# A change to a kernel

A Trainium2 kernel in raw Bass. Each change is traced through the code before it is run; then its result is given, and at the end why.

## The inputs

From the reference program:

~~~python
D_MODEL = 1024
BATCH = 1
SEQ = 512
DEPTH = 1
SB_HEADS = 8
SB_HEAD_DIM = 64
SB_WIDTH = SB_HEADS * SB_HEAD_DIM
Q_BLOCK = 128
CONV_WIDTH = D_MODEL // 2
CONV_K = 3
MEM_LEN = 256
MEM_HEADS = 4
MEM_HEAD_DIM = D_MODEL // MEM_HEADS
FFN_HIDDEN = -(-8 * D_MODEL // (3 * 256)) * 256
EPS = 1e-6
IN_SPLITS = (SB_WIDTH, SB_WIDTH, SB_WIDTH, CONV_WIDTH, CONV_WIDTH, CONV_WIDTH, D_MODEL, D_MODEL)
IN_WIDTH = sum(IN_SPLITS)
GRID_W = 64
CTX_LEN = 256
N_MIXERS = 2
N_MOD = 6
NORM_EPS = 1e-6
NA_HEADS = 16
NA_HEAD_DIM = D_MODEL // NA_HEADS
NA_WIN_H = 8
NA_WIN_W = 16
HY_FILTER_WIDTH = 64
HY_EMB_DIM = 33
HY_BANDS = (HY_EMB_DIM - 1) // 2
HY_SHORT_WIDTH = 3
HY_DECAY_TARGET = 1e-2
HY_SHORT_DECAY_PCT = 0.3
HY_LONG_DECAY_PCT = 1.5
D_FF = 2816
FFN_CONV_WIDTH = 3
_drawn_inputs = setup_inputs
def setup_inputs(seed=0):
    out = dict(first_inputs(seed))
    for name, value in second_inputs(seed + 1).items():
        if name != "x":
            out[name + "_2"] = value
    return out
def setup_inputs(seed=0):
    import zlib
    import numpy as np
    out = dict(_drawn_inputs(seed))
    spreads = {}
    factors = {'norm_mem_q': 8.0,
     'norm_mem_kv': 7.546,
     'l0_norm1_2': 8.0,
     'l0_na_q_gain_2': 8.0,
     'l0_na_k_gain_2': 8.0,
     'l0_na_rpb_2': 8.0,
     'l0_ffn_conv_b_2': 29.532,
     'l0_norm2_2': 7.713}
    for name, (base, spread) in spreads.items():
        noise = np.random.default_rng([zlib.crc32(name.encode()), seed]).standard_normal(out[name].shape)
        drawn = base * np.exp(spread * noise) if base else spread * noise
        out[name] = __import__('jax').numpy.asarray(drawn.astype(out[name].dtype))
    for name, factor in factors.items():
        out[name] = (out[name] * factor).astype(out[name].dtype)
    return out
~~~

## The kernel

This version passes the check below. Parts that the changes do not touch are left out, as marked.

~~~python
from contextlib import ExitStack
import numpy as np
import concourse.bass as bass
from concourse import mybir
F32 = mybir.dt.float32
F32R = mybir.dt.float32r
ACT = mybir.ActivationFunctionType
ALU = mybir.AluOpType
AX = mybir.AxisListType
P = 128
SEQ, MEM, CTX, D = 512, 256, 256, 1024
KT = D // P
TT = SEQ // P
SB_HEADS, SB_DIM = 8, 64
MEM_HEADS, MEM_DIM = 4, 256
# ... lines 16 to 20 left out
EPS = 1e-6
NEG = -1.0e30
C_IDENT, C_TRI, C_ONES, C_MASK, C_ONE, C_EPS, C_HEADS, C_WIN = 0, 128, 256, 384, 512, 513, 514, 516
C_ALL = C_WIN + 96
LAYERS = [("v", 2, 2048), ("qk", 4, 2048), ("gates", 8, 2048), ("conv_in", 4, 2048), ("conv_gate", 2, 2048),
# ... lines 26 to 35 left out
def layer_table():
    table, at = {}, 0
    for n, (name, units, size) in enumerate(LAYERS):
        after = LAYERS[n + 1][2] if n + 1 < len(LAYERS) else 0
# ... lines 40 to 53 left out
def each(eng, n, base, body):
# ... lines 55 to 82 left out
def program(nc, t, consts, out):
    tab = layer_table()
    n_units = sum(x[1] for x in tab.values())
    ctx = ExitStack()
    with ctx:
        base = 16512
        def place(name, off, shape, dt=F32):
            return nc.alloc_sbuf_tensor_at(name, shape, dt, offset=base + 4 * off)
        xT = place("xT", 0, [P, KT, SEQ])
# ... lines 92 to 98 left out
        vecA = place("vecA", 25704, [P, 112])
        vecB = place("vecB", 25816, [P, 120])
        small = place("small", 25936, [P, 432])
        G = 26368
        ident = cst[:, C_IDENT:C_IDENT + P]
        one = cst[:, C_ONE:C_ONE + 1]
        eps = cst[:, C_EPS:C_EPS + 1]
        r_ident, r_tri, r_ones, r_mask = (cstr[:, P * n:P * n + P] for n in range(4))
        std = small[:, 0:4]
        rstd = small[:, 4:8]
        sumsq = small[:, 8:16]
        std0 = small[:, 16:24]
        rstd0 = small[:, 24:32]
        nmax = small[:, 32:40]
        den = small[:, 40:48]
        rden = small[:, 48:56]
        V_MIX, V_MQ, V_MKV, V_FFN, V_FIN, V_N1, V_N2, V_CONV, V_C, V_CC, V_QG, V_KG, V_CB = \
            0, 8, 16, 24, 32, 40, 48, 56, 68, 76, 84, 85, 86
        NA_ROWS = 108
        V_BMOD, V_CW = 0, 48
        NB_ROWS = 114
        vcol = lambda n: vecA[:, n:n + 1]
        tb = [place("tb0", G + 9728, [P, 512]), place("tb1", G + 24064, [P, 512])]
# ... lines 122 to 127 stand in the diff
        rowsA = place("rowsA", G + 20480, [P, P])
        rowsB = place("rowsB", G + 20608, [P, P])
        junk = place("junk", 16384, [P, D])
        qk_hi = place("qk_hi", G + 0, [P, 8, SEQ], F32R)
        qk_lo = place("qk_lo", G + 4096, [P, 8, SEQ], F32R)
        v_hi = place("v_hi", G + 8192, [P, TT, 512], F32R)
        v_lo = place("v_lo", G + 10240, [P, TT, 512], F32R)
# ... lines 135 to 143 left out
        mn = place("mn", G + 8192, [P, 4, D])
        hm_hi = place("hm_hi", G + 2048, [P, KT, MEM], F32R)
        hm_lo = place("hm_lo", G + 6144, [P, KT, MEM], F32R)
        ctxT = place("ctxT", G + 24576, [P, KT, CTX])
        mc_junk = place("mc_junk", G + 6144, [P, D])
# ... lines 149 to 157 left out
        em = place("em", G + 20480, [P, 2, TT, MEM])
# ... lines 159 to 169 left out
        mod_acc = [place(f"mod_acc{b}", G + 11776 + 256 * b, [P, 256]) for b in range(2)]
        MOD_CHUNKS = 24
        MOD_STEPS = [(c, vec) for c in range(8) for vec in range(2)] + [(c, 0) for c in range(8, MOD_CHUNKS)]
        MOD_UNITS = [("up0", i) for i in range(2, FH)] + [("down0", i) for i in range(KT)] + \
            [("up1", i) for i in range(FH)] + [("down1", i) for i in range(5)]
        def mod_step_in(name, i):
            j = MOD_UNITS.index((name, i)) if (name, i) in MOD_UNITS else len(MOD_STEPS)
            return j if j < len(MOD_STEPS) else None
        def mod_columns_in(name, i):
            j = MOD_UNITS.index((name, i)) - 1 if (name, i) in MOD_UNITS else -1
            return j if j >= 0 else None
        silu_c = small[:, 56:72]
# ... lines 182 to 193 stand in the diff
        k_raw = place("k_raw", G + 12288, [P, KT, SEQ])
        k_lo = place("k_lo", G + 12288, [P, KT, SEQ], F32R)
# ... lines 196 to 217 stand in the diff
        gc = place("gc", G + 7688, [P, 2, SEQ])
        gf = place("gf", G + 8712, [P, 2, SEQ])
        out_rows = place("out_rows", G + 16384, [P, TT, D])
        v_scr = nc.dram_tensor("v_scr", (KT, P, SEQ + CTX), F32).ap()
        PITCH = 15 * 48
        TABLE = NA_HEADS * PITCH
# ... lines 224 to 226 left out
        ps = ctx.enter_context(nc.psum_tensor("ps", [P, 8, 512], F32))
        def bank(n, cols=512):
            return ps[:, n, 0:cols]
        def sem(name):
            return ctx.enter_context(nc.semaphore(name))
        w_dma = [sem(f"w_dma{s}") for s in range(2)]
        w_hi, w_lo, pe_done, evac = sem("w_hi"), sem("w_lo"), sem("pe_done"), sem("evac")
        cst_in, vec_in = sem("cst_in"), sem("vec_in")
        x_in = [sem(f"x_in{n}") for n in range(TT)]
        mc_in = [sem(f"mc_in{n}") for n in range(4)]
        cstr_done, vec_T, vec_sb = sem("cstr_done"), sem("vec_T"), sem("vec_sb")
        ss_x, std_x, rstd_x = sem("ss_x"), sem("std_x"), sem("rstd_x")
# ... lines 239 to 245 stand in the diff
        ybf_done, yb_hi_done = sem("ybf_done"), sem("yb_hi_done")
        vt_ps, vt_hi, vt_lo, vm_hi_done = sem("vt_ps"), sem("vt_hi"), sem("vt_lo"), sem("vm_hi_done")
        z_ps, z_abs, z_exp, z_ln, sp_done, sp_hi, sp_lo = (sem(n) for n in (
            "z_ps", "z_abs", "z_exp", "z_ln", "sp_done", "sp_hi", "sp_lo"))
        tri_ps, wt_done, wt_hi, wt_lo, pv_ps, o_hi_done, o_lo_done = (sem(n) for n in (
            "tri_ps", "wt_done", "wt_hi", "wt_lo", "pv_ps", "o_hi_done", "o_lo_done"))
        mc_ss, mc_std, mc_rstd, mc_scaled, mc_T, mc_hi, mc_lo = (sem(n) for n in (
            "mc_ss", "mc_std", "mc_rstd", "mc_scaled", "mc_T", "mc_hi", "mc_lo"))
        sig_done = sem("sig_done")
        br_step, mg_done, mg_hi = sem("br_step"), sem("mg_done"), sem("mg_hi")
        ms_ps, ms_max, ms_exp, ms_rden, ms_norm, mp_ps, mp_hi, mp_lo, mo_ps, mo_hi, mo_lo = (sem(n) for n in (
            "ms_ps", "ms_max", "ms_exp", "ms_rden", "ms_norm", "mp_ps", "mp_hi", "mp_lo", "mo_ps", "mo_hi", "mo_lo"))
        silu_done, af_done, a_hi_done = (sem(n) for n in ("silu_done", "af_done", "a_hi_done"))
        gate_scaled, up_scaled, r_ffn_done = sem("gate_scaled"), sem("up_scaled"), sem("r_ffn_done")
        silu_c_done, mod_mul, mod_step, mod_ps, mod_sb, mod_vec = (sem(n) for n in (
            "silu_c_done", "mod_mul", "mod_step", "mod_ps", "mod_sb", "mod_vec"))
        mod_in = [sem(f"mod_in{b}") for b in range(2)]
        rpb_zero, rpb_in, rpb_copy, rpb_out = sem("rpb_zero"), sem("rpb_in"), sem("rpb_copy"), sem("rpb_out")
        xfin, hc_t, hc_h, hc_l = sem("xfin"), sem("hc_t"), sem("hc_h"), sem("hc_l")
        v_spill = sem("v_spill")
        hn_sq, hn_ps, hn_sd, hn_rd, hn_x, hn_r, hn_t, hn_hi, hn_lo = (sem(n) for n in (
            "hn_sq", "hn_ps", "hn_sd", "hn_rd", "hn_x", "hn_r", "hn_t", "hn_hi", "hn_lo"))
        vw_done = sem("vw_done")
        vp_in = [sem(f"vp_in{b}") for b in range(2)]
        gb_in = [sem(f"gb_in{b}") for b in range(2)]
        bias_done = sem("bias_done")
        nv_ps, nv_hi, nv_lo = sem("nv_ps"), sem("nv_hi"), sem("nv_lo")
        ns_ps, ns_red, ns_max, ns_exp, ns_rden, ns_norm = (sem(n) for n in (
            "ns_ps", "ns_red", "ns_max", "ns_exp", "ns_rden", "ns_norm"))
        np_ps, np_h, np_l, no_ps, no_hi, no_lo = (sem(n) for n in ("np_ps", "np_h", "np_l", "no_ps", "no_hi", "no_lo"))
        gs_zero, gs_done, gc_step, gl_done, gf_done, ga_hi = (sem(n) for n in (
            "gs_zero", "gs_done", "gc_step", "gl_done", "gf_done", "ga_hi"))
        out_T, out_sb, out_dma = sem("out_T"), sem("out_sb"), sem("out_dma")
# ... lines 279 to 303 left out
        def head_tiles(job, m):
# ... lines 305 to 307 left out
            full, high, low = (job[x][:, 2 * j + m, :] for x in ("raw", "hi", "lo"))
# ... lines 309 to 439 left out
        def _(act):
# ... lines 441 to 446 left out
            def next_split(name, i, s, last):
                b, _, size, after = tab[name]
                if not last or after:
                    split_w(b + i + 1, 1 - s, after if last else size)
            def norm_std(n):
                act.wait_ge(stat_ps, n + 1)
                act.activation(std, bank(7)[:, 0:4], ACT.Sqrt, bias=eps, scale=1.0 / D).then_inc(std_done, 1)
# ... lines 454 to 479 left out
            for i in range(n):
# ... lines 481 to 483 left out
                for m in range(2):
                    act.activation(qk_hi[:, 2 * i + m, :], bank(2 * s + m), ACT.Copy,
                                   scale=SB_DIM ** -0.5 if i < 2 else 1.0).then_inc(split_hi, 1)
# ... lines 487 to 542 left out
            def mod_multiply(name, i):
                j = mod_step_in(name, i)
                if j is None:
                    return
                c, vec = MOD_STEPS[j]
                act.wait_ge(mod_in[c % 2], 16 * (c // 2 + 1))
                if j:
                    act.wait_ge(mod_step, 3 * j)
                for k in range(KT):
                    last = act.activation(mod_tmp[:, k, :], mod_raw[c % 2][:, k, :], ACT.Copy,
                                          scale=silu_c[:, 8 * vec + k:8 * vec + k + 1])
                last.then_inc(mod_mul, 1)
            def squares(name, per, after=None, walk=over):
                b, n, _, _ = tab[name]
                sq = squares_of[name]
                def body(i, s, last):
                    next_split(name, i, s, last)
                    mod_multiply(name, i)
                    act.wait_ge(evac, b + i + 1)
                    for m in range(per):
                        act.activation(sq[:, at(m if per == 2 else s, 1), :], xT[:, at(i * per + m), :],
                                       ACT.Square).then_inc(x_sq, 1)
                    if after:
                        after(i)
                walk(act, n, b, body)
# ... lines 568 to 590 left out
            def mem_q_high(i):
# ... lines 592 to 595 left out
                for m in range(2):
                    act.activation(qm_hi[i % 2][:, m, :], bank(2 * (u % 2) + m), ACT.Copy,
                                   scale=MEM_DIM ** -0.5).then_inc(split_hi, 1)
# ... lines 599 to 607 left out
            def mem_out(g):
                for m in range(2):
                    act.wait_ge(mo_ps, 2 * g + m + 1)
                    act.activation(h_hi[:, 2 * g + m, :], bank(6 + m), ACT.Copy).then_inc(mo_hi, 1)
# ... lines 612 to 620 left out
            act.activation(silu_c, vecA[:, V_C:V_C + 16], ACT.Silu).then_inc(silu_c_done, 1)
# ... lines 622 to 648 left out
            def x_squares(i):
                for m in range(2):
                    act.activation(sq[:, m, :], xT[:, 2 * i + m, :], ACT.Square).then_inc(x_sq, 1)
            def x_gain_high(i):
                for k in (2 * i, 2 * i + 1):
                    act.activation(xg_hi[:, k, :], xT[:, k, :], ACT.Copy, scale=vcol(V_FFN + k)).then_inc(hhi, 1)
            for i in range(4):
                split_ahead(o0 + i + 2)
                act.wait_ge(evac, o0 + i + 1)
# ... lines 658 to 663 left out
            norm_std(1)
            act.preload_act_table(ACT.Silu)
            def up(name, count):
                b, n, _, _ = tab[name]
                def body(i, s, last):
                    if count or i:
                        next_split(name, i, s, last)
                    mod_multiply(name, i)
# ... lines 672 to 674 left out
                    act.activation(a_hi[:, at(i), :], af[:, at(s), :], ACT.Copy).then_inc(a_hi_done, 1)
                each(act, n, b, body)
            act.wait_ge(silu_c_done, 1)
            up("up0", 0)
            b, n, _, _ = tab["down0"]
            for i in range(n):
                next_split("down0", i, (b + i) % 2, i == n - 1)
# ... lines 682 to 703 stand in the diff
                if src_c is not None:
                    act.activation(hsqc[:, :, :], src_c[:, 2 * j:2 * j + 2, :], ACT.Square).then_inc(hn_sq, 1)
            def head_norm(job):
                ctx_too = job["hi_c"] is not None
                act.wait_ge(hn_ps, job["unit"] + 1)
                act.activation(hn_std[:, 0:24 if ctx_too else 16], hstat(ctx_too),
                               ACT.Sqrt, bias=eps, scale=1.0 / NA_DIM).then_inc(hn_sd, 1)
                for m in range(3 if ctx_too else 2):
                    full, high, _ = head_tiles(job, m)
                    act.wait_ge(hn_t, job["round"] + m + 1)
                    act.activation(high, full, ACT.Copy).then_inc(hn_hi, 1)
            b, n, _, _ = tab["na_qkv"]
            for i in range(n):
                s = (b + i) % 2
                if i:
                    next_split("na_qkv", i, s, i == n - 1)
# ... lines 720 to 724 left out
                if i < 8:
                    act.wait_ge(evac, b + i + 1)
# ... lines 727 to 732 left out
            def na_v(buf, r, count):
                act.wait_ge(nv_ps, count)
                cols = 512 if r < 2 else 256
                act.activation(vt_h[buf][:, 4 * r:4 * r + cols // P, :].rearrange("p c n -> p (c n)"), bank(7, cols),
                               ACT.Copy).then_inc(nv_hi, 1)
            def na_out(a, half, count):
                act.wait_ge(no_ps, count)
                rows = slice(64 * half, 64 * half + 64)
                act.activation(q_hi[rows, at(a), :].rearrange("p o (r t c) -> p (o t) r c", t=4, c=16),
                               bank(6)[0:64, :].rearrange("p (t r c) -> p t r c", t=4, r=8), ACT.Copy).then_inc(no_hi, 1)
            def na_pair(a, buf, first=False, last=False):
                for st in range(8):
# ... lines 745 to 748 left out
                    act.activation(np_hi[:, st % 2, :], bank(4 + st % 2), ACT.Copy).then_inc(np_h, 1)
# ... lines 750 to 789 left out
        def _(dve):
# ... lines 791 to 795 left out
            def next_split(name, i, s, last):
                b, _, size, after = tab[name]
                if not last or after:
                    split_w(b + i + 1, 1 - s, after if last else size)
            def low(out, full, high):
                return v.tensor_tensor(out, full, high.bitcast(F32), ALU.subtract)
# ... lines 802 to 813 left out
            def norm_rstd(n):
                dve.wait_ge(std_done, n + 1)
                v.reciprocal(rstd, std).then_inc(rstd_done, 1)
            def norm_spread(n):
                dve.wait_ge(r_ps, n + 2)
# ... lines 819 to 862 left out
            for i in range(SB_HEADS):
# ... lines 864 to 869 left out
                v.tensor_copy(sig[:, :, i, :], ps[:, 2 * s:2 * s + 2, :]).then_inc(evac, 1)
# ... lines 871 to 874 left out
                low(qk_lo[rows, i // 2, :], bank(7)[rows, :], qk_hi[rows, i // 2, :]).then_inc(o_lo_done, 1)
# ... lines 876 to 880 left out
            for i in range(n):
# ... lines 882 to 887 left out
                v.tensor_tensor(c[:, 2:2 + SEQ], bank(2 * s + 1), usb[:, i % 2, :], ALU.mult).then_inc(evac, 1)
                dve.wait_ge(evac, b + i + 1)
                v.tensor_scalar(cv[:, i, :], c[:, 2:2 + SEQ], vcol(V_CONV + 8 + i), None, ALU.mult).then_inc(conv_step, 1)
                for tap in (1, 0):
                    dve.wait_ge(conv_step, 3 * i + 2 - tap)
                    v.scalar_tensor_tensor(cv[:, i, :], c[:, tap:tap + SEQ], vcol(V_CONV + 4 * tap + i), cv[:, i, :],
                                           ALU.mult, ALU.add).then_inc(conv_step, 1)
            dve.wait_ge(conv_step, 12)
            b, n, _, _ = tab["conv_gate"]
            for i in range(n):
                s = (b + i) % 2
                next_split("conv_gate", i, s, i == n - 1)
                dve.wait_ge(pe_done, b + i + 1)
                if i:
                    dve.wait_ge(evac, b + i)
# ... lines 903 to 908 left out
                last.then_inc(evac, 1)
            b, n, _, _ = tab["branch"]
            dve.wait_ge(sig_done, KT)
            for i in range(n):
                s = (b + i) % 2
                next_split("branch", i, s, i == n - 1)
                dve.wait_ge(pe_done, b + i + 1)
                if i:
                    dve.wait_ge(evac, b + i)
                for m in range(2):
                    j = 2 * i + m
                    v.tensor_tensor(mg[:, m, :], bank(2 * s + m), sig[:, 0, j, :], ALU.mult)
                    last = v.tensor_tensor(mt[:, m, :], bank(4 + 2 * s + m), sig[:, 1, j, :], ALU.mult)
                    last.then_inc(br_step, 1)
                for m in range(2):
                    j = 2 * i + m
                    dve.wait_ge(br_step, j + 1)
                    v.tensor_tensor(mg[:, m, :], mg[:, m, :], mt[:, m, :], ALU.add).then_inc(mg_done, 1)
                for m in range(2):
                    j = 2 * i + m
                    dve.wait_ge(mg_hi, j + 1)
                    last = low(h_lo[:, j, :], mg[:, m, :], h_hi[:, j, :])
                last.then_inc(evac, 1)
            def mod_sum(name, i):
                j = mod_step_in(name, i)
                if j is None:
                    return
                dve.wait_ge(mod_mul, j + 1)
                v.tensor_tensor(mod_tmp[:, 0:4, :], mod_tmp[:, 0:4, :], mod_tmp[:, 4:8, :], ALU.add).then_inc(mod_step, 1)
                dve.wait_ge(mod_step, 3 * j + 1)
                v.tensor_tensor(mod_tmp[:, 0:2, :], mod_tmp[:, 0:2, :], mod_tmp[:, 2:4, :], ALU.add).then_inc(mod_step, 1)
                dve.wait_ge(mod_step, 3 * j + 2)
# ... lines 941 to 958 stand in the diff
                def body(i, s, last):
                    next_split(name, i, s, last)
                    mod_sum(name, i)
                    dve.wait_ge(pe_done, b + i + 1)
                    for m in range(per):
                        x = xT[:, at(i * per + m), :]
                        y = ps[:, 2 * s + m:2 * s + m + 1, :]
                        if gate is None:
                            r = v.tensor_tensor(x, x, y, ALU.add)
                        else:
                            r = v.scalar_tensor_tensor(x, y, modv[:, at(i * per + (gate + m))], x, ALU.mult, ALU.add)
                    r.then_inc(evac, 1)
                    for m in range(0 if norm is None else per):
                        dve.wait_ge(x_sq, i * per + (KT * norm + m + 1))
                        dve.wait_ge(x_acc, i * per + ((KT + 1) * norm + m + 1))
                        v.tensor_tensor(sqacc[:, :], sqacc[:, :], sq[:, m if per == 2 else s, :], ALU.add).then_inc(x_acc, 1)
                    if after:
                        after(i)
                if norm is not None:
                    v.memset(sqacc[:, :], 0.0).then_inc(x_acc, 1)
                walk(dve, n, b, body)
            def mc_low(i):
                if i in (1, 2):
                    for k in range(4 * i - 4, 4 * i):
# ... lines 983 to 985 left out
                        v.tensor_copy(ctxT[:, k, :], ps[:, 4 + k % 4, 256:512]).then_inc(mc_lo, 1)
            dve.wait_ge(mc_std, 1)
            v.reciprocal(rstd0[:, 4:8], std0[:, 4:8]).then_inc(mc_rstd, 1)
            dve.wait_ge(mc_rstd, 1)
            for n in range(4):
                v.tensor_scalar(mn[:, n, :], mn[:, n, :], rstd0[:, 4 + n:5 + n], None, ALU.mult).then_inc(mc_scaled, 1)
            update("mix", 2, 0, after=mc_low)
            b, n, _, _ = tab["mem_k"]
            for i in range(n):
# ... lines 995 to 1006 left out
                last.then_inc(evac, 1)
            def mem_v_low(u, head):
                dve.wait_ge(vm_hi_done, head + 1)
                cols = slice(256 * head, 256 * head + 256)
                low(vm_lo[:, :, cols], vm_bank(u % 2), vm_hi[:, :, cols]).then_inc(evac, 1)
            def mem_q_low(i):
# ... lines 1013 to 1017 left out
                last.then_inc(evac, 1)
# ... lines 1019 to 1023 left out
            def mem_out(g):
                for m in range(2):
                    dve.wait_ge(mo_hi, 2 * g + m + 1)
                    low(h_lo[:, 2 * g + m, :], bank(6 + m), h_hi[:, 2 * g + m, :]).then_inc(mo_lo, 1)
# ... lines 1028 to 1076 left out
            def x_sums(i):
                for m in range(2):
                    dve.wait_ge(x_sq, KT + 2 * i + m + 1)
                    dve.wait_ge(x_acc, KT + 1 + 2 * i + m + 1)
                    v.tensor_tensor(sqacc[:, :], sqacc[:, :], sq[:, m, :], ALU.add).then_inc(x_acc, 1)
            def x_gain_low(i):
                for k in (2 * i, 2 * i + 1):
                    dve.wait_ge(hhi, 2 * KT + k + 1)
                    v.scalar_tensor_tensor(xg_lo[:, k, :], xT[:, k, :], vcol(V_FFN + k), xg_hi[:, k, :].bitcast(F32),
                                           ALU.mult, ALU.subtract).then_inc(hlo, 1)
            v.memset(sqacc[:, :], 0.0).then_inc(x_acc, 1)
            for i in range(4):
                dve.wait_ge(pe_done, o0 + i + 1)
# ... lines 1090 to 1092 left out
                last.then_inc(evac, 1)
# ... lines 1094 to 1101 left out
            norm_rstd(1)
            norm_spread(1)
            v.tensor_copy(r_ffn[:, :, :], ps[:, 6:7, :]).then_inc(r_ffn_done, 1)
            dve.wait_ge(r_ffn_done, 1)
            def up(name, count):
                b, n, _, _ = tab[name]
                def body(i, s, last):
                    if count or i:
                        next_split(name, i, s, last)
                    mod_sum(name, i)
                    dve.wait_ge(pe_done, b + i + 1)
                    v.tensor_tensor(sg[:, at(s), :], ps[:, 2 * s:2 * s + 1, :], r_ffn[:, :, :], ALU.mult).then_inc(gate_scaled, 1)
                    v.tensor_tensor(af[:, at(s), :], ps[:, 2 * s + 1:2 * s + 2, :], r_ffn[:, :, :], ALU.mult).then_inc(up_scaled, 1)
                    dve.wait_ge(up_scaled, count + i + 1)
                    dve.wait_ge(silu_done, count + i + 1)
                    v.tensor_tensor(af[:, at(s), :], af[:, at(s), :], sg[:, at(s), :], ALU.mult).then_inc(af_done, 1)
                    dve.wait_ge(a_hi_done, count + i + 1)
                    low(a_lo[:, at(i), :], af[:, at(s), :], a_hi[:, at(i), :]).then_inc(evac, 1)
                each(dve, n, b, body)
# ... lines 1121 to 1144 stand in the diff
                    v.scalar_tensor_tensor(h_lo[:, k, :], tb[k % 2][:, :], modv[:, shift + k:shift + k + 1],
                                           h_hi[:, k, :].bitcast(F32), ALU.add, ALU.subtract).then_inc(hlo, 1)
                for k in range(KT):
                    if k >= 2:
                        dve.wait_ge(hlo, KT * n + k - 1)
                    v.scalar_tensor_tensor(tb[k % 2][:, :], xT[:, k, :], gain[:, k:k + 1], bank(6),
                                           ALU.mult, ALU.mult).then_inc(ht, 1)
                    if k:
# ... lines 1153 to 1158 stand in the diff
                v.reciprocal(hn_rstd[:, 0:cols], hn_std[:, 0:cols]).then_inc(hn_rd, 1)
                gain = qgain if job["hi_c"] is None else vcol(V_KG)
                j = job["j"]
                dve.wait_ge(hn_rd, job["unit"] + 1)
                j, r, n = job["j"], job["round"], 3 if job["hi_c"] is not None else 2
                def expand(m):
                    v.tensor_copy(rexp[m % 2][:, :, :], hn_rstd[:, 8 * m:8 * m + 8].rearrange("p (h o) -> p h o", o=1)
                                  .to_broadcast([P, 8, 64])).then_inc(hn_x, 1)
                def apply(m):
# ... lines 1168 to 1175 left out
                    v.scalar_tensor_tensor(out, x, gain, y, ALU.mult, ALU.mult).then_inc(hn_t, 1)
                def lower(m):
                    full, high, lo = head_tiles(job, m)
                    dve.wait_ge(hn_hi, r + m + 1)
                    low(lo, full, high).then_inc(hn_lo, 1)
# ... lines 1181 to 1194 left out
            for i in range(n):
# ... lines 1196 to 1200 left out
                dve.wait_ge(pe_done, b + i + 1)
# ... lines 1202 to 1204 left out
                if i >= 8:
# ... lines 1206 to 1210 left out
                    v.tensor_copy(v_out[:, :, SEQ:SEQ + CTX], c_bank).then_inc(evac, 1)
                elif i < 4:
                    v.tensor_copy(k_raw[:, j:j + 2, :], x_banks)
                    v.tensor_copy(kc_raw[:, j:j + 2, :], c_bank).then_inc(evac, 1)
                else:
                    v.tensor_copy(q_raw[:, j:j + 2, :], x_banks).then_inc(evac, 1)
            def na_den_step(g, tau):
                dve.wait_ge(ns_exp, g + 1)
                v.reciprocal(na_rden[:, tau:tau + 1], na_den[:, tau:tau + 1]).then_inc(ns_rden, 1)
# ... lines 1220 to 1246 left out
            def na_max_step_in(a, st, b):
# ... lines 1248 to 1252 left out
                v.tensor_tensor_reduce(out=ps[:, tau, 0:256], in0=ps[:, tau, 0:256],
                                       in1=bias[b][:, (0, 1, 1, 2)[tau], :, :].rearrange("p i j -> p (i j)"),
                                       scale=1.0, scalar=-3.0e38, op0=ALU.add, op1=ALU.max,
# ... lines 1256 to 1282 left out
            def up_conv(name, count):
                b, n, _, _ = tab[name]
                def body(i, s, last, split=True):
# ... lines 1286 to 1291 left out
                    for tap in (1, 2):
                        dve.wait_ge(gc_step, 3 * i + (3 * count + tap))
                        v.scalar_tensor_tensor(c, g[:, :, tap:tap + SEQ], vecB[:, at(i + (V_CW + count + FT * tap))], c,
                                               ALU.mult, ALU.add).then_inc(gc_step, 1)
                    dve.wait_ge(gl_done, i + (count + 1))
                    v.tensor_tensor(gf[:, at(s), :], ps[:, 2 * s:2 * s + 1, :], gl[:, at(s), :], ALU.mult).then_inc(gf_done, 1)
                    dve.wait_ge(ga_hi, i + (count + 1))
                    low(a_lo[:, at(i), :], gf[:, at(s), :], an_hi[:, at(i), :]).then_inc(evac, 1)
# ... lines 1300 to 1308 left out
        def _(pe):
            mm = nc.tensor.matmul
# ... lines 1311 to 1314 left out
            def unit(u):
                pe.wait_ge(w_lo, u + 1)
                if not isinstance(u, int) or u >= 2:
                    pe.wait_ge(evac, u - 1)
            def pair_unit(u, s, x_h, x_l, cols=SEQ, arrive=None):
# ... lines 1320 to 1327 left out
                last.then_inc(pe_done, 1)
# ... lines 1329 to 1339 left out
            def down_layer(name, source, a_hi):
                b, n, _, _ = tab[name]
                def body(i, s, last, follow=False):
                    unit(b + i)
                    for k in range(FH):
                        if follow:
                            pe.wait_ge(evac, tab[source][0] + k + 1)
                        w = slice(128 * k, 128 * k + 128)
                        r = product(bank(2 * s), whi[s][:, w], wlo[s][:, w], a_hi[:, k, :], a_lo[:, k, :],
                                    k == 0, k == FH - 1)
                    r.then_inc(pe_done, 1)
                body(0, b % 2, False, follow=True)
                over(pe, n - 1, b + 1, lambda i, s, last: body(i + 1, s, last))
            def norm_stats(n, acc):
                pe.wait_ge(x_acc, acc)
                for q in range(TT):
                    last = mm(bank(7)[:, q:q + 1], (sqacc if n else sqacc_mix)[:, q * P:q * P + P], one, start=True, stop=True)
                last.then_inc(stat_ps, 1)
            def norm_spread(n):
                pe.wait_ge(rstd_done, n + 1)
                for q in range(TT):
                    last = nc.tensor.transpose(bank(6)[:, q * P:q * P + P], rstd[:, q:q + 1].to_broadcast([P, P]), ident)
                last.then_inc(r_ps, 1)
            def mod_columns(j):
                c, vec = MOD_STEPS[j]
                pe.wait_ge(mod_step, 3 * j + 3)
                for m in range(2):
                    o = 48 * vec + 2 * c + m
                    last = mm(bank(5)[:, o:o + 1], mod_acc[j % 2][:, m * P:m * P + P], one, start=True, stop=True)
                last.then_inc(mod_ps, 1)
            pe.wait_ge(cst_in, 16)
            for n in range(TT):
                pe.wait_ge(x_in[n], 16)
                for k in range(KT):
                    nc.tensor.transpose(bank(k)[:, n * P:n * P + P], xn[:, n, k * P:k * P + P], ident).then_inc(xT_ps, 1)
            pe.wait_ge(rstd_x, 1)
            pe.wait_ge(xT_dve, 4)
            for q in range(TT):
                last = nc.tensor.transpose(bank(6)[:, q * P:q * P + P], rstd0[:, q:q + 1].to_broadcast([P, P]), ident)
            last.then_inc(r_ps, 1)
            pe.wait_ge(xT_act, 4)
            pe.wait_ge(vec_in, 16 * 17)
            nc.tensor.transpose(bank(0)[:, 0:NA_ROWS], rowsA[0:NA_ROWS, :], ident[0:NA_ROWS, 0:NA_ROWS]).then_inc(vec_T, 1)
            nc.tensor.transpose(bank(1)[:, 0:NB_ROWS], rowsB[0:NB_ROWS, :], ident[0:NB_ROWS, 0:NB_ROWS]).then_inc(vec_T, 1)
            pe.wait_ge(vec_sb, 2)
            b, n, _, _ = tab["v"]
            for i in range(n):
                s = (b + i) % 2
                unit(b + i)
                for k in range(KT):
                    if i == 0:
                        pe.wait_ge(hlo, k + 1)
                    for q in range(TT):
                        tokens, w = slice(q * P, q * P + P), slice(256 * k, 256 * k + 256)
                        last = product(ps[:, 2 * s + q // 2, 256 * (q % 2):256 * (q % 2) + 256], h_hi[:, k, tokens], h_lo[:, k, tokens],
                                       whi[s][:, w], wlo[s][:, w], k == 0 and q % 2 == 0, k == KT - 1, skip_group_check=True)
                last.then_inc(pe_done, 1)
# ... lines 1397 to 1431 left out
            def beside(u, k0, k1, x_h=h_hi, x_l=h_lo):
# ... lines 1433 to 1439 left out
                if k1 == KT:
                    last.then_inc(pe_done, 1)
# ... lines 1442 to 1571 left out
            norm_spread(1)
# ... lines 1573 to 1579 left out
            def down_unit(name, source, i):
                u = tab[name][0] + i
                unit(u)
                for k in range(FH):
                    if i == 0:
                        pe.wait_ge(evac, tab[source][0] + k + 1)
                    if k == 5 and mod_columns_in(name, i) is not None:
                        mod_columns(mod_columns_in(name, i))
                    w = slice(128 * k, 128 * k + 128)
                    r = product(bank(2 * (u % 2)), whi[u % 2][:, w], wlo[u % 2][:, w], a_hi[:, k, :], a_lo[:, k, :], k == 0, k == FH - 1)
                r.then_inc(pe_done, 1)
            for i in range(2, n):
                up_unit("up0", i)
            for i in range(KT):
                down_unit("down0", "up0", i)
            for i in range(FH):
# ... lines 1596 to 1606 stand in the diff
                                       hc_hi[:, k, :], hc_lo[:, k, :], k == 0, k == KT - 1)
                return last
# ... lines 1609 to 1617 stand in the diff
                pairs_of = cst[:, C_HEADS:C_HEADS + 2]
                for m in range(2):
                    for q in range(TT):
                        last = mm(bank(6)[:, 8 * m + 2 * q:8 * m + 2 * q + 2], hsq[:, m, q * P:q * P + P], pairs_of,
                                  start=True, stop=True)
                for m in range(2 if ctx_too else 0):
                    for q in range(2):
                        last = mm(bank(6)[:, 16 + 4 * m + 2 * q:18 + 4 * m + 2 * q], hsqc[:, m, q * P:q * P + P], pairs_of,
                                  start=True, stop=True)
                last.then_inc(hn_ps, 1)
            def hn_sq_count(job):
                return 2 * (job["unit"] + 1) if job["unit"] < 4 else 8 + job["unit"] - 3
# ... lines 1630 to 1635 stand in the diff
                    pe.wait_ge(evac, tab["na_qkv"][0] + i)
                for q in range(TT):
                    last = nc.tensor.transpose(bank(head_bank(i, m))[:, q * P:q * P + P],
                                               rexp[m % 2][:, 2 * q:2 * q + 2, :].rearrange("p h n -> p (h n)"), ident)
                last.then_inc(hn_r, 1)
            b, n, _, _ = tab["na_qkv"]
            for i in range(n):
# ... lines 1643 to 1645 left out
                for k in range(KT):
                    if i == 0:
                        pe.wait_ge(hlo, 3 * KT + k + 1)
                    for m in range(2):
                        w = slice(256 * k + 128 * m, 256 * k + 128 * m + 128)
# ... lines 1651 to 1657 left out
                if i in (2, 3):
                    pe.wait_ge(hn_t, 3 * (i - 2) + 2)
                    last = context_part(b + i, s)
# ... lines 1661 to 1666 left out
                last.then_inc(pe_done, 1)
            pe.wait_ge(hn_lo, 20)
            pe.wait_ge(evac, b + n)
# ... lines 1670 to 1817 left out
~~~

## The check

Each version is built for the chip and then run in the instruction-level simulator with its race detector on. The run must end, and the outputs must be finite and agree with the reference within bounds. A version can fail by a data race, a semaphore race, a deadlock, NaN or inf, wrong values, a read of memory that it has not written, or a refusal by the build. The simulator fills memory that was never written with NaN and refuses most reads of bytes that still belong to an earlier tile.

## Change 1, to the kernel above

~~~diff
--- before.py
+++ after.py
@@ -122,6 +122,8 @@
         tb3 = [tb[0], place("tb3", G + 11776, [P, 512])]
         sq = place("sq", G + 10240, [P, 2, SEQ])
         sqacc = place("sqacc", G + 11264, [P, SEQ])
+        sq_fin = place("sq_fin", G + 22016, [P, 2, SEQ])
+        sqacc_fin = place("sqacc_fin", G + 23040, [P, SEQ])
         sq_mix = place("sq_mix", G + 23552, [P, 2, SEQ])
         sqacc_mix = place("sqacc_mix", G + 22528, [P, SEQ])
         xn = place("x_rows", G + 16384, [P, TT, D])
@@ -182,12 +184,13 @@
         modv = small[:, 72:136]
         gain1, gain2, gain1c = (small[:, x:x + 8] for x in (136, 144, 152))
         qgain = small[:, 160:161]
+        eps_sq = small[:, 184:185]
         na_nmax_c, na_max, na_nmax = (small[:, x:x + 4] for x in (164, 168, 172))
         na_den, na_rden = small[:, 176:180], small[:, 180:184]
         rpb_pad = place("rpb_pad", 25936 + 200, [120, 2, 48])
         hn_std = place("hn_std", 25936 + 296, [P, 24])
         hn_rstd = place("hn_rstd", 25936 + 320, [P, 24])
-        q_hi = place("q_hi", G + 0, [P, KT, SEQ], F32R)
+        q_hi = place("q_hi", G + 20480, [P, KT, SEQ], F32R)
         q_raw = place("q_raw", G + 4096, [P, KT, SEQ])
         q_lo = place("q_lo", G + 4096, [P, KT, SEQ], F32R)
         k_hi = place("k_hi", G + 8192, [P, KT, SEQ], F32R)
@@ -196,22 +199,22 @@
         kc_hi = place("kc_hi", G + 16384, [P, KT, CTX], F32R)
         kc_raw = place("kc_raw", G + 18432, [P, KT, CTX])
         kc_lo = place("kc_lo", G + 18432, [P, KT, CTX], F32R)
-        hc_hi = place("hc_hi", G + 20480, [P, KT, CTX], F32R)
-        hc_lo = place("hc_lo", G + 22528, [P, KT, CTX], F32R)
+        hc_hi = place("hc_hi", G + 0, [P, KT, CTX], F32R)
+        hc_lo = place("hc_lo", G + 2048, [P, KT, CTX], F32R)
         v_out = place("v_out", G + 24576, [P, 2, SEQ + CTX])
         hsq = place("hsq", G + 24576, [P, 2, SEQ])
         hsqc = place("hsqc", G + 25600, [P, 2, CTX])
         rexp = [place("rexp0", G + 26112, [P, 8, 64]), place("rexp1", G + 25600, [P, 8, 64])]
-        vw = place("vw", G + 25344, [P, TT, 8, 32])
+        vw = place("vw", G + 25600, [P, TT, 8, 32])
         vw_first = place("vw_first", 18944 + 1280, [P, TT, 8, 32])
         vt_h = [place(f"vt_h{b}", 16384 + 1280 * b, [P, 10, P], F32R) for b in range(2)]
         vt_l = [place(f"vt_l{b}", 18944 + 1280 * b, [P, 10, P], F32R) for b in range(2)]
         sc = place("sc", 21504, [P, 4, 512])
         np_hi = place("np_hi", 23552, [P, 2, 512], F32R)
-        np_lo = place("np_lo", G + 24320, [P, 2, 512], F32R)
-        vp = [place(f"vp{b}", G + 20480 + 768 * b, [P, SEQ + CTX]) for b in range(2)]
-        bias = [place(f"bias{b}", G + 22016 + 768 * b, [P, 3, 8, 32]) for b in range(2)]
-        gb = [place(f"gb{b}", G + 23552 + 384 * b, [P, 8, 48]) for b in range(2)]
+        np_lo = place("np_lo", G + 24576, [P, 2, 512], F32R)
+        vp = [place(f"vp{b}", G + 768 * b, [P, SEQ + CTX]) for b in range(2)]
+        bias = [place(f"bias{b}", G + 1536 + 768 * b, [P, 3, 8, 32]) for b in range(2)]
+        gb = [place(f"gb{b}", G + 3072 + 384 * b, [P, 8, 48]) for b in range(2)]
         an_hi = place("an_hi", G + 0, [P, FH, SEQ], F32R)
         gs = place("gs", G + 5632, [P, 2, 516])
         gl = place("gl", G + 6664, [P, 2, SEQ])
@@ -239,7 +242,7 @@
         xT_ps, xT_dve, xT_act = sem("xT_ps"), sem("xT_dve"), sem("xT_act")
         stat_ps, std_done, rstd_done, r_ps = sem("stat_ps"), sem("std_done"), sem("rstd_done"), sem("r_ps")
         ht, hhi, hlo = sem("ht"), sem("hhi"), sem("hlo")
-        x_sq, x_acc = sem("x_sq"), sem("x_acc")
+        x_sq, x_acc, eps_sq_done = sem("x_sq"), sem("x_acc"), sem("eps_sq_done")
         split_hi = sem("split_hi")
         usb_done, conv_step = sem("usb_done"), sem("conv_step")
         cu_zero = sem("cu_zero")
@@ -682,22 +685,27 @@
                 mod_multiply("down0", i)
             up("up1", FH)
             act.preload_act_table(ACT.Sqrt)
-            squares("down1", 1, walk=each)
-            norm_std(2)
-            act.wait_ge(hc_t, KT)
-            act.activation(hc_hi[:, :, :], ctxT[:, :, :], ACT.Copy).then_inc(hc_h, 1)
+            b, n, _, _ = tab["down1"]
+            for i in range(n):
+                next_split("down1", i, (b + i) % 2, i == n - 1)
+                mod_multiply("down1", i)
+                act.wait_ge(evac, b + i + 1)
+                act.activation(sq[:, i % 2, :], xT[:, i, :], ACT.Square).then_inc(x_sq, 1)
+                act.activation(sq_fin[:, i % 2, :], xT[:, i, :], ACT.Square, scale=vcol(V_FIN + i)).then_inc(x_sq, 1)
+                if i == 5:
+                    act.wait_ge(hc_t, KT)
+                    act.activation(hc_hi[:, :, :], ctxT[:, :, :], ACT.Copy).then_inc(hc_h, 1)
             next_split("na_qkv", 0, tab["na_qkv"][0] % 2, False)
-            for k in range(KT):
-                act.wait_ge(xfin, k + 1)
-                if k >= 2:
-                    act.wait_ge(x_acc, (KT + 1) * 3 + k)
-                act.activation(sq[:, k % 2, :], xT[:, k, :], ACT.Square).then_inc(x_sq, 1)
+            act.wait_ge(eps_sq_done, 1)
+            act.wait_ge(stat_ps, 3)
+            act.activation(std, bank(7)[:, 0:4], ACT.Sqrt, bias=eps_sq, scale=1.0 / D).then_inc(std_done, 1)
+            act.wait_ge(stat_ps, 4)
+            act.activation(std0[:, 0:4], bank(7)[:, 8:12], ACT.Sqrt, bias=eps, scale=1.0 / D).then_inc(std_done, 1)
             def high_parts_shifted(n, shift, tb):
                 for k in range(KT):
                     act.wait_ge(ht, KT * (n - 1) + k + 1)
                     act.activation(h_hi[:, k, :], tb[k % 2][:, :], ACT.Identity,
                                    bias=modv[:, shift + k:shift + k + 1]).then_inc(hhi, 1)
-            norm_std(3)
             high_parts_shifted(3, 0, tb3)
             def head_squares(src, j, src_c=None):
                 act.activation(hsq[:, :, :], src[:, 2 * j:2 * j + 2, :], ACT.Square).then_inc(hn_sq, 1)
@@ -941,18 +949,25 @@
                 if j >= 2:
                     dve.wait_ge(mod_ps, j - 1)
                 v.tensor_tensor(mod_acc[j % 2][:, :], mod_tmp[:, 0, :], mod_tmp[:, 1, :], ALU.add).then_inc(mod_step, 1)
+            def context_vectors():
+                dve.wait_ge(mod_ps, 16)
+                v.tensor_tensor(modv[:, 48:64], bank(5)[:, 48:64], vecB[:, V_BMOD:V_BMOD + 16], ALU.add).then_inc(mod_sb, 1)
+                dve.wait_ge(mod_sb, 1)
+                v.scalar_tensor_tensor(gain1c, modv[:, 56:64], 1.0, vecA[:, V_N1:V_N1 + 8], ALU.add, ALU.mult).then_inc(mod_vec, 1)
+                dve.wait_ge(mod_vec, 1)
+                for k in range(KT):
+                    v.tensor_scalar(ctxT[:, k, :], ctxT[:, k, :], gain1c[:, k:k + 1], modv[:, 48 + k:49 + k],
+                                    ALU.mult, ALU.add).then_inc(hc_t, 1)
             def mod_vectors():
                 dve.wait_ge(mod_ps, len(MOD_STEPS))
                 v.tensor_tensor(modv[:, 0:48], bank(5)[:, 0:48], vecB[:, V_BMOD:V_BMOD + 48], ALU.add).then_inc(mod_sb, 1)
-                v.tensor_tensor(modv[:, 48:64], bank(5)[:, 48:64], vecB[:, V_BMOD:V_BMOD + 16], ALU.add).then_inc(mod_sb, 1)
                 v.tensor_scalar(qgain, vcol(V_QG), NA_DIM ** -0.5, None, ALU.mult).then_inc(mod_sb, 1)
                 dve.wait_ge(mod_sb, 3)
-                for o, scale, gain in ((gain1, 8, V_N1), (gain2, 32, V_N2), (gain1c, 56, V_N1)):
+                for o, scale, gain in ((gain1, 8, V_N1), (gain2, 32, V_N2)):
                     v.scalar_tensor_tensor(o, modv[:, scale:scale + 8], 1.0, vecA[:, gain:gain + 8], ALU.add, ALU.mult).then_inc(mod_vec, 1)
                 dve.wait_ge(mod_vec, 3)
-                for k in range(KT):
-                    v.tensor_scalar(ctxT[:, k, :], ctxT[:, k, :], gain1c[:, k:k + 1], modv[:, 48 + k:49 + k],
-                                    ALU.mult, ALU.add).then_inc(hc_t, 1)
+                v.tensor_tensor(gain1, gain1, vecA[:, V_FIN:V_FIN + 8], ALU.mult).then_inc(mod_vec, 1)
+                dve.wait_ge(mod_vec, 4)
             def update(name, per, norm=None, gate=None, after=None, walk=over):
                 b, n, _, _ = tab[name]
                 sq, sqacc = squares_of.get(name), sums_of.get(name)
@@ -1121,24 +1136,32 @@
             up("up0", 0)
             update("down0", 1, walk=each)
             up("up1", FH)
-            update("down1", 1, 2, walk=each, after=lambda i: mod_vectors() if i == 5 else None)
-            norm_rstd(2)
-            dve.wait_ge(hc_h, 1)
-            low(hc_lo[:, :, :], ctxT[:, :, :], hc_hi[:, :, :]).then_inc(hc_l, 1)
+            v.memset(eps_sq, EPS * EPS).then_inc(eps_sq_done, 1)
             v.memset(sqacc[:, :], 0.0).then_inc(x_acc, 1)
+            v.memset(sqacc_fin[:, :], 0.0).then_inc(x_acc, 1)
+            b, n, _, _ = tab["down1"]
+            for i in range(n):
+                next_split("down1", i, (b + i) % 2, i == n - 1)
+                mod_sum("down1", i)
+                if i == 4:
+                    context_vectors()
+                if i == 5:
+                    mod_vectors()
+                if i == 6:
+                    dve.wait_ge(hc_h, 1)
+                    low(hc_lo[:, :, :], ctxT[:, :, :], hc_hi[:, :, :]).then_inc(hc_l, 1)
+                dve.wait_ge(pe_done, b + i + 1)
+                v.tensor_tensor(xT[:, i, :], xT[:, i, :], bank(2 * ((b + i) % 2)), ALU.add).then_inc(evac, 1)
+                for m, (total, part) in enumerate(((sqacc, sq), (sqacc_fin, sq_fin))):
+                    dve.wait_ge(x_sq, 2 * KT + 2 * i + m + 1)
+                    dve.wait_ge(x_acc, 2 * (KT + 1) + 2 * i + m + 2)
+                    v.tensor_tensor(total[:, :], total[:, :], part[:, i % 2, :], ALU.add).then_inc(x_acc, 1)
+            next_split("na_qkv", 0, tab["na_qkv"][0] % 2, False)
+            dve.wait_ge(std_done, 3)
+            v.reciprocal(rstd, std).then_inc(rstd_done, 1)
+            dve.wait_ge(std_done, 4)
+            v.reciprocal(rstd0[:, 0:4], std0[:, 0:4]).then_inc(rstd_done, 1)
             norm_spread(2)
-            def take_squares(k):
-                dve.wait_ge(x_sq, KT * 3 + k + 1)
-                dve.wait_ge(x_acc, (KT + 1) * 3 + k + 1)
-                v.tensor_tensor(sqacc[:, :], sqacc[:, :], sq[:, k % 2, :], ALU.add).then_inc(x_acc, 1)
-            for k in range(KT):
-                v.scalar_tensor_tensor(xT[:, k, :], xT[:, k, :], vcol(V_FIN + k), bank(6), ALU.mult, ALU.mult).then_inc(xfin, 1)
-                if k:
-                    take_squares(k - 1)
-            take_squares(KT - 1)
-            norm_rstd(3)
-            next_split("na_qkv", 0, tab["na_qkv"][0] % 2, False)
-            norm_spread(3)
             def norm_apply_shifted(n, gain, shift, tb):
                 def lo(k):
                     dve.wait_ge(hhi, KT * n + k + 1)
@@ -1153,6 +1176,9 @@
                         lo(k - 1)
                 lo(KT - 1)
             norm_apply_shifted(3, gain1, 0, tb3)
+            dve.wait_ge(r_ps, 5)
+            for k in range(KT):
+                v.scalar_tensor_tensor(xT[:, k, :], xT[:, k, :], vcol(V_FIN + k), bank(7), ALU.mult, ALU.mult).then_inc(xfin, 1)
             def head_norm(i, job):
                 cols = 24 if job["hi_c"] is not None else 16
                 dve.wait_ge(hn_sd, job["unit"] + 1)
@@ -1596,11 +1622,9 @@
                 up_unit("up1", i)
             for i in range(KT):
                 down_unit("down1", "up1", i)
-            norm_stats(2, 27)
-            norm_spread(2)
-            def context_part(u, s):
+            def context_part(u, s, halves=(0, 1)):
                 unit(u)
-                for m in range(2):
+                for m in halves:
                     for k in range(KT):
                         w = slice(256 * k + 128 * m, 256 * k + 128 * m + 128)
                         last = product(bank(4 + s)[:, 256 * m:256 * m + 256], whi[s][:, w], wlo[s][:, w],
@@ -1609,9 +1633,22 @@
             b = tab["na_qkv"][0]
             pe.wait_ge(hc_l, 1)
             context_part(b, b % 2)
-            norm_stats(3, 36)
-            norm_spread(3)
-            context_part(b + 1, (b + 1) % 2)
+            pe.wait_ge(x_acc, 4 * (KT + 1))
+            for q in range(TT):
+                tokens = slice(q * P, q * P + P)
+                mm(bank(7)[:, q:q + 1], sqacc_fin[:, tokens], one, start=True, stop=False)
+                last = mm(bank(7)[:, q:q + 1], sqacc[:, tokens], eps, start=False, stop=True)
+            last.then_inc(stat_ps, 1)
+            for q in range(TT):
+                last = mm(bank(7)[:, 8 + q:9 + q], sqacc[:, q * P:q * P + P], one, start=True, stop=True)
+            last.then_inc(stat_ps, 1)
+            context_part(b + 1, (b + 1) % 2, (0,))
+            norm_spread(2)
+            context_part(b + 1, (b + 1) % 2, (1,))
+            pe.wait_ge(rstd_done, 4)
+            for q in range(TT):
+                last = nc.tensor.transpose(bank(7)[:, q * P:q * P + P], rstd0[:, q:q + 1].to_broadcast([P, P]), ident)
+            last.then_inc(r_ps, 1)
             def head_stats(job):
                 ctx_too = job["hi_c"] is not None
                 pe.wait_ge(hn_sq, hn_sq_count(job))
@@ -1630,6 +1667,8 @@
             def head_spread(i, job, m):
                 r = job["round"] + m
                 pe.wait_ge(hn_x, r + 1)
+                if r == 0:
+                    pe.wait_ge(xfin, KT)
                 if m == 2:
                     pe.wait_ge(hn_t, r - 1)
                 if m == 1:
~~~

### Trace

1. The hunks in order.
- sq_fin is placed at G+22016..23040 and sqacc_fin at G+23040..23552.
- eps_sq is small column 184. q_hi moves to G+20480..24576, and hc_hi/hc_lo to G+0..4096.
- vw moves to G+25600 and np_lo to G+24576. vp, bias and gb move to G+0..3840.
- Semaphore eps_sq_done is new.
- ACT: down1 is written out with two squares per trip, hc_hi at i==5, and Sqrt reads of bank 7 columns 0:4 and 8:12.
- DVE: context_vectors runs at i==4 (bank 5), mod_vectors at i==5, and hc_lo at i==6. There are two running sums, rstd and rstd0, and xfin now follows norm_apply_shifted.
- PE: context_part takes halves. Two statistic groups go into bank 7, rstd0 is spread into bank 7, and head_spread waits on xfin.

2. Is the algebra right? The final norm gives y = x·g/sqrt(S/D+eps). The second norm divides by sqrt(mean(y²)+eps). Combined, this is x·g/sqrt(Sf/D + eps·S/D + eps²). PE forms Sf·1 + S·eps, and ACT applies `scale=1.0 / D` and `bias=eps_sq`, which holds EPS². gain1 is multiplied by V_FIN after mod_vec reaches 3. The values agree. In the q loop each start=True clears flags only after the previous column has closed, so accumulation is sound.

3. Counters. x_acc enters at 18, and the memsets take it to 20.
- Trip 0 waits for 20 and 21, trip 1 for 22 and 23, and trip 7 for 34 and 35. The end is 36 = `4 * (KT + 1)`.
- x_sq enters at 16. Trip 0 waits for 17 and 18, trip 7 for 31 and 32.
- stat_ps, std_done and rstd_done end at 4. r_ps reaches 4 from norm_spread(2) and 5 from the bank 7 spread, matching `dve.wait_ge(r_ps, 5)`.
- mod_sb goes 1, then 3. mod_vec goes 1, 3, 4, and hc_t reaches 8. All are met.

4. Slot reuse of sq and sq_fin. ACT trip i waits for evac b+i+1. DVE issued that add after trip i-1 had waited for x_acc 20+2(i-1), which covers both sums of trip i-2. Slot i%2 is free.

5. Can the new waits cycle? ACT at i=5 needs hc_t 8 from DVE i=4. DVE i=4 needs mod_ps 16 from PE in `context_vectors`. DVE i=5 needs mod_ps 32, which comes from PE down1 unit 4, and that unit needs mod_step 96 from DVE i=3. DVE i=6 needs hc_h from ACT i=5, and ACT needs evac of i=5. PE context_part(b) needs hc_l. ACT and DVE both split unit b+1 before waiting on the statistics. No cycle appears.

6. Is bank 5 safe at DVE i==4? The lists give MOD_UNITS 9+8+11+5 = 33 entries and MOD_STEPS 32. down1 trips 0..3 perform steps 28..31, and PE down1 units 0..4 perform columns 27..31.
- context_vectors waits `dve.wait_ge(mod_ps, 16)`, which was met long before. Columns 48:64 come from the vec=1 steps among 0..15, so their values are ready.
- PE unit 4 runs `mod_columns(31)` at k==5, writing bank(5) columns 46 and 47. Its gates are w_lo for the unit, evac b+3 and mod_step 96. The weight split and mod_sum come from trip 3, and evac b+3 is trip 2's.
- DVE passed pe_done b+4 in trip 3, so columns 27..30 are complete, but nothing has waited on the columns of unit 4.
- DVE's `v.tensor_tensor(modv[:, 48:64], bank(5)[:, 48:64], ...)` and that PE write are therefore unordered. They touch different columns of the same bank and the same quadrants.

7. Do disjoint columns excuse this? The Trainium skill's PSUM page says no. A TensorE write and a VectorE read in one bank and quadrant at once raise a collision whatever the columns, and the guard must be by bank. The old placement read bank 5 only behind `dve.wait_ge(mod_ps, len(MOD_STEPS))`, with every column write finished. The finding stands.

8. Bank 7. PE ends its first group with `last.then_inc(stat_ps, 1)` and proceeds without a wait to four matmuls into `bank(7)[:, 8 + q:9 + q]`. ACT wakes at `act.wait_ge(stat_ps, 3)` and reads `bank(7)[:, 0:4]`. The only later tie is stat_ps 4, which ACT takes after this read. This is a second unordered same-bank pair, ScalarE read against TensorE write, and the four matmuls come right after the increment. The DVE side is clean, since reciprocal reads only SBUF.

9. The later spread into bank 7 waits for `rstd_done, 4`, which follows both ACT reads. The bank 6 spread waits for rstd_done 3. head_spread waits `pe.wait_ge(xfin, KT)` before its first transposes, covering DVE's bank 7 reads if head_bank names that bank.

10. Is half 1 of context_part(b+1) damaged by its start flag? Half 0 has finished accumulating, and flags alone are cleared, not data. Bank 5 was read by mod_vectors before hc_l, so its overwrite is ordered.

11. Placements. hc_hi at G+0 is written during down1. The place of a_hi, a_lo, xg and mod_raw is in lines left out, so overlap with them or with sq_fin cannot be settled. tb1 at G+24064 lies inside the new q_hi, but norm 3 uses tb3, made of tb0 and G+11776. ctxT ends at byte 16512+4·52992 = 228480, under 229376, and vw ends at the same point. vp, bias and gb reuse hc; the waits on their loads are left out.

12. xT is scaled after norm_apply_shifted. lo(7) waits on hhi, which waits on ht, so the reads are complete. ACT's squares of xT were finished before x_acc 36. eps_sq is written before eps_sq_done, and ACT waits for it.

13. Weighing: algebra, counts and waits hold together. Two accesses share a PSUM bank with unordered TensorE writes, first bank 5 at down1 trip 4, then bank 7 between the statistic groups. The doubt is whether the detector judges by bank or only by bytes. The forecast is a data race in the form of a PSUM bank conflict, first at bank 5 or, failing that, at bank 7.

Verdict before the run: it fails with a data race (chance of passing: 36 in 100).

### Result

The version failed with a data race.

~~~text
PsumBankConflict: PSUM bank conflict (core 0): DVE READ(ps) and the earlier PE WRITE(ps) both use PSUM bank 5, partitions 0-31, and nothing orders them: the earlier instruction is PE instruction #4385 and engine DVE is only synchronized with PE instructions through #4368.
Prior Instruction I-9698 :  PE Matmult out=[dt.float32@ps_set+2607:[[4096, 128], [1, 1]]] in=[dt.float32@cst_58_set+512:[[612, 128], [1, 1]], dt.float32@mod_acc1_119_set+128:[[256, 128], [1, 128]]] start_tensor_calc=True stop_tensor_calc=True tile_size=(128, 128) tile_position=(0, 0)  update:S[mod_ps]++1
Current Instruction I-3768 : DVE TensorTensor wait:S[mod_ps]>=16 out=[dt.float32@small_62_set+120:[[432, 128], [1, 16]]] in=[dt.float32@ps_set+2608:[[4096, 128], [1, 16]], dt.float32@vecB_61_set:[[120, 128], [1, 16]]] op=AluOpType.add  update:S[mod_sb]++1
~~~

## Trying a fix

Step 6 found this: PE #4385 writes ps+2607, bank 5 column 47, from `mod_columns(31)`; the DVE read at ps+2608 waits only for mod_ps 16. Waiting for all 32 increments would order it. Step 8 found the same slip in bank 7, where the patch has both statistic groups precede ACT's first read.

~~~diff
--- before.py
+++ after.py
@@ -698,7 +698,6 @@
             next_split("na_qkv", 0, tab["na_qkv"][0] % 2, False)
             act.wait_ge(eps_sq_done, 1)
-            act.wait_ge(stat_ps, 3)
+            act.wait_ge(stat_ps, 4)
             act.activation(std, bank(7)[:, 0:4], ACT.Sqrt, bias=eps_sq, scale=1.0 / D).then_inc(std_done, 1)
-            act.wait_ge(stat_ps, 4)
             act.activation(std0[:, 0:4], bank(7)[:, 8:12], ACT.Sqrt, bias=eps, scale=1.0 / D).then_inc(std_done, 1)
             def high_parts_shifted(n, shift, tb):
@@ -951,5 +950,5 @@
                 v.tensor_tensor(mod_acc[j % 2][:, :], mod_tmp[:, 0, :], mod_tmp[:, 1, :], ALU.add).then_inc(mod_step, 1)
             def context_vectors():
-                dve.wait_ge(mod_ps, 16)
+                dve.wait_ge(mod_ps, len(MOD_STEPS))
                 v.tensor_tensor(modv[:, 48:64], bank(5)[:, 48:64], vecB[:, V_BMOD:V_BMOD + 16], ALU.add).then_inc(mod_sb, 1)
                 dve.wait_ge(mod_sb, 1)
~~~

Column step 31 needs mod_step 96 and the unit 4 weights, both from DVE trip 3, and an evac from trip 2, so the wait for mod_ps 32 in trip 4 closes no cycle. PE reaches stat_ps 4 without waiting for ACT, and writes bank 7 again only after rstd_done 4. Both conflicts go. The remaining risk is the moved tiles, whose neighbours and load waits are partly left out; a hidden race there is possible, but passing is somewhat likelier. Chance of passing: 66 in 100.

The patched version passed the check.

The run confirms that the two patched waits suffice for the check; nothing ran on a chip. The patch cures the fault. It gives up DVE's vec 1 read beside PE's last column step and ACT's first Sqrt beside the second statistic group. Calling `context_vectors()` at `i == 5` is another place to mend bank 5. The bank 7 hunk was not tested alone. "PE reaches stat_ps 4 without waiting for ACT" is too wide: PE's x_acc 36 rests on ACT's squares; between the groups it waits for nothing.

## Why change 1 failed

The deciding rule is conflict by bank and quadrant whatever the columns. It is in both the message and the Trainium skill's page on PSUM. By that page a chip is exposed too: overlapping accesses raise `PSUM_COLLISION` and colliding reads mostly return wrong data.

Before the change, the read of columns 48 to 63 stood in `mod_vectors()`, behind `dve.wait_ge(mod_ps, len(MOD_STEPS))`.

The trace in hindsight. The forecast was right. Step 6 decided it, and step 7 supplied the bank rule. Recounted: 9+8+11+5 = 33 units and 32 steps, with FH = 11 inferred from `gs` starting at G + 5632, since its definition is left out; PE writes the last step's columns in down1 unit 4.

The result settles step 13's doubt: for PSUM accesses by two different engines, the detector judges by bank and partitions, not by bytes. Step 8's second pair, ACT's read of `bank(7)[:, 0:4]` against PE's writes at columns 8 to 11, was not reached by the failing run. The patched version orders it through stat_ps 4, so no run shows it alone. The overlaps that step 11 left open, and step 9's bank 7 cover through the unseen `head_bank`, raised nothing in the patched version's check.

To carry over. When a PSUM read is moved earlier behind a smaller semaphore count, list every later matmul that still writes any column of that bank and quadrant, and check that each is ordered with the read.
